# A change to a kernel

A Trainium2 kernel in raw Bass. Each change is traced through the code before it is run; then its result is given, and at the end why.

## The inputs

From the reference program:

~~~python
D_MODEL = 1024
BATCH = 1
SEQ = 1024
DEPTH = 1
DEC_BATCH = 8
DEC_SEQ = 8
PAST_LEN = 2048
PAGE_SIZE = 128
MIX_WIDTH = D_MODEL
DA_WIDTH = MIX_WIDTH // 2
DA_HEAD_DIM = 64
DA_HEADS = DA_WIDTH // (2 * DA_HEAD_DIM)
HG_WIDTH = MIX_WIDTH - DA_WIDTH
HG_EXPAND = 128
HG_HEADS = HG_WIDTH // HG_EXPAND
HG_DV = HG_WIDTH // HG_HEADS
HG_CHUNK = 64
Q_BLOCK = 128
N_GROUPS = 4
EXPERTS_PER_GROUP = 4
N_EXPERTS = N_GROUPS * EXPERTS_PER_GROUP
TOP_K_INNER = 2
EXPERT_FF = D_MODEL // 4
IN_COLS = 3 * DA_WIDTH + 4 * HG_WIDTH
EPS = 1e-6
NEG_INF = -1e30
kernel_name = "hymba_diffattn_hgrn2_hiermoe_step"
~~~

The reference program's inputs, by name, type and shape:

~~~text
x_prompt: float32 [1, 1024, 1024]
x_sample: float32 [8, 8, 1024]
cache_k: float32 [1, 160, 128, 4, 128]
cache_v: float32 [1, 160, 128, 4, 128]
state_hgrn: float32 [1, 8, 4, 128, 128]
page_table: int32 [8, 16]
norm1_w: float32 [1, 1024]
w_in: float32 [1, 1024, 3584]
q_norm_w: float32 [1, 64]
k_norm_w: float32 [1, 64]
lambda_q1: float32 [1, 64]
lambda_k1: float32 [1, 64]
lambda_q2: float32 [1, 64]
lambda_k2: float32 [1, 64]
subln_w: float32 [1, 128]
hg_lb: float32 [2, 512]
hg_norm_w: float32 [1, 128]
w_out: float32 [1, 1024, 1024]
norm2_w: float32 [1, 1024]
w_router_grp: float32 [1, 1024, 4]
b_router_grp: float32 [1, 4]
w_router_exp: float32 [1, 1024, 16]
b_router_exp: float32 [1, 16]
w_gate: float32 [1, 16, 1024, 256]
w_up: float32 [1, 16, 1024, 256]
w_down: float32 [1, 16, 256, 1024]
~~~

## The kernel

This version passes the check below. Parts that the changes do not touch are left out, as marked.

~~~python
from contextlib import ExitStack
import concourse.bass as bass
from concourse import mybir
F32 = mybir.dt.float32
I32 = mybir.dt.int32
U8 = mybir.dt.uint8
ALU = mybir.AluOpType
ACT = mybir.ActivationFunctionType
AX = mybir.AxisListType
D = 1024
KD = D // 128
SEQ = 1024
NT = SEQ // 128
DB, DS = 8, 8
NS = DB * DS
TOK = SEQ + NS
TILES = NT + 1
GROUPS = [(0, 384), (384, 384), (768, 320)]
HEADS = 4
PAGE = 128
PAGES = 16
PG = 4
NPG = PAGES // PG
NE, NG, EG = 16, 4, 4
# ... lines 25 to 37 left out
class Steps:
    def __init__(self, eng, sem):
        self.eng, self.sem, self.n, self.turn, self.per = eng, sem, 0, 0, 0
    def __call__(self, ins):
        ins.then_inc(self.sem, 1)
        self.n += 1
    def wait(self):
        self.eng.wait_ge(self.sem, self.turn * self.per + self.n)
    def begin(self, turn, per):
        self.turn, self.per, self.start = turn, per, self.n
# ... lines 48 to 58 left out
        sb = lambda n, s, dt=F32: ctx.enter_context(nc.sbuf_tensor(n, s, dt))
        m.ident = sb("ident", [128, 128])
# ... lines 61 to 80 left out
        m.ps = ctx.enter_context(nc.psum_tensor("ps", [128, 8, 512], F32))
# ... lines 82 to 99 left out
    sb = lambda n, s, dt=F32: ctx.enter_context(nc.sbuf_tensor(n, s, dt))
    made = []
    def sem(n):
        made.append(ctx.enter_context(nc.semaphore(n)))
        return made[-1]
    sem.made = made
# ... lines 106 to 111 left out
def norm_phase(nc, a, m):
    with ExitStack() as ctx:
        sb, sem = scope(nc, ctx)
# ... lines 115 to 150 left out
        def _(pool):
# ... lines 152 to 156 left out
            step.wait()
# ... lines 158 to 161 left out
            step.wait()
            step(pool.memset(m.halves[0:64, 0:64], 1.0 / 64))
            step.wait()
            step(pool.memset(m.halves[64:128, 64:128], 1.0 / 64))
            step.wait()
        POOL_ALL = 11
        @block.sync
        def _(sp):
# ... lines 170 to 185 left out
        def _(act):
            step = Steps(act, act_step)
            def scale_tile(t, u, n, turn):
                act.wait_ge(x_in[u], turn * 16 + 16)
                step(act.activation(junk[0:n, :], xb[0:n, u, :], ACT.Square, accum_out=ss[0:n, u:u + 1]))
                step.wait()
                step(act.activation(rs[0:n, u:u + 1], ss[0:n, u:u + 1], ACT.Ln, scale=1.0 / D, bias=m.eps[0:n, :]))
                step.wait()
                step(act.activation(rs[0:n, u:u + 1], rs[0:n, u:u + 1], ACT.Exp, scale=-0.5))
                step.wait()
                if not isinstance(t, int) or t >= 2:
                    act.wait_ge(transposed, (t - 1) * 2)
                act.activation(xs[0:n, u, :], xb[0:n, u, :], ACT.Copy, scale=rs[0:n, u:u + 1]).then_inc(xs_ready, 1)
# ... lines 199 to 212 left out
        def _(pe):
# ... lines 214 to 231 left out
        def _(dve):
# ... lines 233 to 240 left out
            step.wait()
# ... lines 242 to 244 left out
            step.wait()
            dve.sem_inc(small, 1)
# ... lines 247 to 260 left out
            step.wait()
            step(dve.tensor_scalar(m.coef[:, 1:2], prod[:, 0, 0:1], LAM_INIT, None, ALU.subtract))
            step(dve.reciprocal(hm[:, :], hs[:, :]))
            step.wait()
            step(dve.tensor_tensor(m.lb[:, :], hb[:, 0, :], hm[:, :], ALU.mult))
            step.wait()
            step(dve.tensor_scalar(m.lb1[:, :], m.lb[:, :], -1.0, 1.0, ALU.mult, ALU.add))
            step.wait()
def attention_phase(nc, a, out, m):
    w_in_d = a.w_in[0, :, :].rearrange("(k p) c -> p k c", p=128)
    with ExitStack() as ctx:
        sb, sem = scope(nc, ctx)
# ... lines 273 to 277 left out
        P = sb("a_P", [128, 2, SEQ])
        A = sb("a_A", [128, SEQ])
        AT = sb("a_AT", [128, SEQ])
# ... lines 281 to 294 left out
        kt_done, kt_ready = sem("a_kt_done"), sem("a_kt_ready")
        stored = sem("a_stored")
        saved = sem("a_saved")
        scored, max_ready, exp_done = sem("a_scored"), sem("a_max_ready"), sem("a_exp_done")
        a_ready, at_done, at_ready, av_done = sem("a_a_ready"), sem("a_at_done"), sem("a_at_ready"), sem("a_av_done")
# ... lines 300 to 306 left out
        def _(sp):
# ... lines 308 to 311 left out
            sp.sem_inc(stored, 1)
            with sp.Fori(0, HEADS) as h:
                for n, w in enumerate((wq, wk, wv)):
                    sp.wait_ge(projected[n] if n < 2 else v8_done, h + 1)
                    sp.dma_start(w[:, :, :], w_in_d[:, :, bass.ds(h * 128 + n * 512, 128)]).then_inc(w_in[n], 16)
# ... lines 317 to 319 left out
                sp.wait_ge(kt_ready, h + 1)
# ... lines 321 to 324 left out
        def _(pool):
            for s in old_sems:
                pool.sem_clear(s)
            pool.sem_inc(saved, 1)
# ... lines 329 to 339 left out
        def _(pe):
# ... lines 341 to 356 left out
            for s in (*projected, v8_done, at_done):
                pe.sem_inc(s, 1)
            with pe.Fori(0, HEADS) as h:
# ... lines 360 to 378 left out
                last.then_inc(kt_done, 1)
                pe.wait_ge(kt_ready, h + 1)
                def score(i):
                    L = (i + 1) * 128
                    for mm in range(2):
                        if i:
                            pe.wait_ge(exp_done, h * 16 + 2 * i - 1 + mm)
                        for c in range(0, L, 512):
                            w0 = min(512, L - c)
                            last = pe.matmul(m.ps[:, 2 * mm + c // 512, 0:w0],
                                             qT[64 * mm:64 * mm + 64, i * 128:i * 128 + 128],
                                             kT[64 * mm:64 * mm + 64, c:c + w0], start=True, stop=True)
                        last.then_inc(scored, 1)
                score(0)
                for i in range(NT):
# ... lines 394 to 396 left out
                    if i:
                        pe.wait_ge(at_ready, h * NT + i)
# ... lines 399 to 401 left out
                    last.then_inc(at_done, 1)
                    pe.wait_ge(at_ready, h * NT + i + 1)
# ... lines 404 to 406 left out
                    last.then_inc(av_done, 1)
# ... lines 408 to 412 left out
        def _(act):
            step = Steps(act, act_step)
            act.sem_inc(o_read, 1)
            load_ln_exp(nc, act)
            with act.Fori(0, HEADS) as h:
                step.begin(h, 2)
                for n, (z, s, banks) in enumerate(((zq, sq, (0, 1, 2)), (zk, sk, (3, 4, 5)))):
                    act.wait_ge(projected[n], h + 1 + 1)
                    for (c0, w0), b in zip(GROUPS, banks):
                        act.activation(z[:, c0:c0 + w0], m.ps[:, b, 0:w0], ACT.Copy)
                        last = act.activation(s[:, c0:c0 + w0], m.ps[:, b, 0:w0], ACT.Square)
                    last.then_inc(squared[n], 1)
                for n, (rr, banks) in enumerate(((rq, (0, 1, 2)), (rk, (3, 4, 5)))):
# ... lines 426 to 431 left out
                def exps(i):
                    L = (i + 1) * 128
                    for mm in range(2):
                        act.wait_ge(max_ready, h * 16 + 2 * i + mm + 1)
                        act.activation(P[:, mm, 0:L], flat[:, 1024 * mm:1024 * mm + L], ACT.Exp,
                                       bias=nmx[:, mm:mm + 1], accum_out=l[:, mm:mm + 1]).then_inc(exp_done, 1)
                exps(0)
                for i in range(NT):
                    act.wait_ge(at_done, h * NT + i + 1 + 1)
                    L = (i + 1) * 128
                    act.activation(AT[:, 0:L], flat[:, 2048:2048 + L], ACT.Copy).then_inc(at_ready, 1)
                    if i + 1 < NT:
                        exps(i + 1)
                act.wait_ge(av_done, h * NT + NT)
                act.wait_ge(head_done, h + 1)
                for g in range(2):
                    step(act.activation(oT[:, g * 512:g * 512 + 512], m.ps[:, 6 + g, :], ACT.Copy))
# ... lines 449 to 458 left out
        def _(dve):
            step = Steps(dve, dve_step)
            dve.sem_inc(head_done, 1)
            with dve.Fori(0, HEADS) as h:
                step.begin(h, 44)
# ... lines 464 to 474 left out
                dve.wait_ge(kt_done, h + 1)
                for g in range(2):
                    step(dve.tensor_copy(kt[:, 4 * g:4 * g + 4, :], m.ps[:, 3 + g, :].rearrange("p (t e) -> p t e", t=4)))
                dve.tensor_copy(kt[0:NS, NT, :], m.ps[0:NS, 5, 0:128]).then_inc(kt_ready, 1)
                def maxes(i):
                    L = (i + 1) * 128
                    for mm in range(2):
                        dve.wait_ge(scored, h * 16 + 2 * i + mm + 1)
                        d = flat[:, 1024 * mm + L - 128:1024 * mm + L]
                        step(dve.tensor_tensor(d, d, m.causal[:, :], ALU.add))
                        step.wait()
# ... lines 486 to 488 left out
                for i in range(NT):
                    L = (i + 1) * 128
                    dve.wait_ge(exp_done, h * 16 + 2 * i + 2)
                    step(dve.reciprocal(r[:, :], l[:, :]))
                    step.wait()
                    step(dve.tensor_tensor(r[:, :], r[:, :], m.coef[:, :], ALU.mult))
                    step.wait()
                    dve.wait_ge(at_done, h * NT + i + 1)
                    step(dve.tensor_scalar(A[:, 0:L], P[:, 0, 0:L], r[:, 0:1], None, ALU.mult))
                    step.wait()
                    dve.scalar_tensor_tensor(A[:, 0:L], P[:, 1, 0:L], r[:, 1:2], A[:, 0:L],
# ... lines 500 to 506 left out
def hgrn_phase(nc, a, out, m):
# ... lines 508 to 512 left out
    with ExitStack() as ctx:
        sb, sem = scope(nc, ctx)
# ... lines 515 to 521 left out
        bmask = sb("h_bmask", [NS, DB])
# ... lines 523 to 525 left out
        E = sb("h_E", [128, 2, TOK])
        X = sb("h_X", [128, 2, TOK])
        AT = sb("h_AT", [128, TILES, 128])
        v = sb("h_v", [128, TILES, 128])
        ket = sb("h_ket", [128, TILES, 128])
        eB = sb("h_eB", [128, NT + DB])
        S = sb("h_S", [128, NT + 1, 128])
        Ss = sb("h_Ss", [128, DB, 128])
        Sn = sb("h_Sn", [128, DB, 128])
        vblk = sb("h_vblk", [NS, DB, 128])
# ... lines 536 to 542 left out
        sub_done, exp_done, x_ready, level_done, level_read = (sem(f"h_{n}") for n in (
            "sub_done", "exp_done", "x_ready", "level_done", "level_read"))
# ... lines 545 to 550 left out
        gate, gate_pool = sem("h_gate"), sem("h_gate_pool")
# ... lines 552 to 563 left out
        def _(sp):
            state = a.state_hgrn[0, :, :, :, :].rearrange("b h k v -> h k b v")
            new = out.hgrn_sample[0, :, :, :, :].rearrange("b h k v -> h k b v")
            sp.sem_inc(stored, 1)
            with sp.Fori(0, HEADS) as h:
                for n in ORDER:
                    sp.wait_ge(v8_done if n == "v" else projected[n], h + 1)
                    sp.dma_start(w[n][:, :, :], w_in_d[:, :, bass.ds(h * 128 + FIRST[n], 128)]).then_inc(w_in[n], 16)
# ... lines 572 to 578 left out
        def _(pool):
# ... lines 580 to 587 left out
            pool.memset(keep[:, SEQ:TOK].rearrange("p (n c) -> p n c", c=DS)[:, :, 0:1], 0.0).then_inc(iota_done, 1)
            with pool.Fori(0, HEADS) as h:
                pool.wait_ge(o_done, h + 1)
                pool.sem_inc(gate_pool, 1)
                pool.memset(AT[:, :, :], 0.0).then_inc(at_zero, 1)
# ... lines 593 to 597 left out
                for lv in range(LEVELS):
                    u = lv % 2
                    pool.wait_ge(exp_done, h * LEVELS + lv + 1)
                    if lv >= 2:
                        pool.wait_ge(level_done, h * NL + lv - 1)
                    ke, _, _ = halves(kk, lv)
                    _, qo, _ = halves(q, lv)
                    ee, eo, _ = halves(E[:, u, :], lv)
                    xe, xo, _ = halves(X[:, u, :], lv)
# ... lines 607 to 609 left out
        def _(pe):
# ... lines 611 to 621 left out
            for s in (*projected.values(), v8_done, o_done):
                pe.sem_inc(s, 1)
            with pe.Fori(0, HEADS) as h:
# ... lines 625 to 640 left out
                for t in range(TILES):
                    last = pe.transpose(flat[0:rows(t), (3072 + t * 128 if t < NT else 2560):(3200 + t * 128 if t < NT else 2688)],
                                        kd[:, cols(t)], m.ident[:, :])
# ... lines 644 to 672 left out
                for t in range(NT):
                    o = flat[:, t * 128:t * 128 + 128]
                    pe.matmul(o, S[:, t, :], qe[:, cols(t)], start=True, stop=False)
                    pe.matmul(o, v[:, t, :], AT[:, t, :], start=False, stop=True)
                for n in range(DB):
                    pe.matmul(m.ps[:, 2, n * DS:n * DS + DS], Ss[:, n, :], qe[:, SEQ + n * DS:SEQ + n * DS + DS],
                              start=(n == 0), stop=False, skip_group_check=True)
                last = pe.matmul(m.ps[:, 2, 0:NS], v[0:NS, NT, :], AT[0:NS, NT, 0:NS], start=False, stop=True,
# ... lines 681 to 687 left out
        def _(act):
            OG = ((0, 0, 512), (1, 512, 512), (2, 1024, NS))
            act.sem_inc(o_read, 1)
            with act.Fori(0, HEADS) as h:
# ... lines 692 to 704 left out
                bs = b[:, SEQ:TOK].rearrange("p (n c) -> p n c", c=DS)[:, :, DS - 1:DS]
                act.activation(eB[:, 0:NT].unsqueeze(2), bp, ACT.Exp)
                act.activation(eB[:, NT:NT + DB].unsqueeze(2), bs, ACT.Exp)
# ... lines 708 to 710 left out
                for lv in range(LEVELS):
                    wd = TOK if lv < SAMPLE_LEVELS else SEQ
                    act.wait_ge(sub_done, h * LEVELS + lv + 1)
                    act.activation(E[:, lv % 2, 0:wd], E[:, lv % 2, 0:wd], ACT.Exp).then_inc(exp_done, 1)
                act.wait_ge(o_done, h + 1 + 1)
                act.wait_ge(head_done, h + 1)
                for bk, s0, n0 in OG:
                    act.activation(oT[:, s0:s0 + n0], m.ps[:, bk, 0:n0], ACT.Copy)
# ... lines 719 to 721 left out
                for bk, (_, s0, n0) in zip((3, 6, 7), OG):
# ... lines 723 to 727 left out
        def _(dve):
# ... lines 729 to 733 left out
            setup.wait()
            setup(dve.tensor_scalar(sh[:, :], si[:, :], 3, None, ALU.logical_shift_right))
            setup.wait()
            setup(dve.tensor_tensor(bmask[:, :], sh[0:NS, 0:DB], ti[0:NS, 0:DB], ALU.is_equal))
            setup.wait()
            for lv in range(LEVELS):
                setup(dve.tensor_scalar(sh[:, :], xi[:, :], lv, None, ALU.logical_shift_right))
                setup.wait()
                setup(dve.scalar_tensor_tensor(mask[:, lv, :], sh[:, :], 1, gt[:, :], ALU.is_equal, ALU.mult))
                setup.wait()
            step = Steps(dve, dve_step)
            dve.sem_inc(head_done, 1)
            dve.sem_inc(mixed, 1)
            with dve.Fori(0, HEADS) as h:
                step.begin(h, 19)
                dve.wait_ge(sig["f"], h + 1)
                step(dve.tensor_scalar(f[:, :], f[:, :], m.lb1[:, bass.ds(h, 1)], m.lb[:, bass.ds(h, 1)], ALU.mult, ALU.add))
                step.wait()
                dve.sem_inc(f_ready, 1)
# ... lines 753 to 756 left out
                for c0, c1, c in ((0, SEQ, 128), (SEQ, TOK, DS)):
# ... lines 758 to 761 left out
                def subs(lv):
# ... lines 763 to 765 left out
                    ee, eo, _ = halves(E[:, lv % 2, :], lv)
                    dve.tensor_tensor(ee, br, be, ALU.subtract)
                    dve.tensor_tensor(eo, bo, br, ALU.subtract).then_inc(sub_done, 1)
                def collect(lv):
                    dve.wait_ge(level_done, h * NL + lv + 1)
                    if lv:
                        dve.wait_ge(level_read, h * NL + lv)
                    dve.sem_inc(gate, 1)
                    u = lv % 2
                    mk = mask[:, lv, :].unsqueeze(1).to_broadcast([128, 4, 128])
                    for g2 in range(2):
                        last = dve.copy_predicated(AT[:, 4 * g2:4 * g2 + 4, :], mk,
                                                   m.ps[:, 2 * u + g2, :].rearrange("p (t n) -> p t n", t=4))
                    if lv in SL:
                        last = dve.copy_predicated(AT[0:NS, NT, 0:NS], mask[0:NS, lv, 0:NS], m.ps[0:NS, 4 + u, 0:NS])
                    last.then_inc(level_read, 1)
# ... lines 782 to 797 left out
                step.wait()
                dve.tensor_tensor(vblk[:, :, :], v[0:NS, NT, :].unsqueeze(1).to_broadcast([NS, DB, 128]),
                                  bmask[:, :].unsqueeze(2).to_broadcast([NS, DB, 128]), ALU.mult).then_inc(v8_ready, 1)
# ... lines 801 to 805 left out
                collect(0)
# ... lines 807 to 810 left out
                for t in range(NT):
                    ins = dve.scalar_tensor_tensor(S[:, t + 1, :], S[:, t, :], eB[:, t:t + 1],
                                                   flat[:, 3072 + t * 128:3200 + t * 128], ALU.mult, ALU.add)
                    step(ins)
                    step.wait()
                dve.sem_inc(s_ready, 1)
                for lv in range(1, NL):
                    collect(lv)
# ... lines 819 to 822 left out
                for n in range(DB):
                    step(dve.scalar_tensor_tensor(Sn[:, n, :], Ss[:, n, :], eB[:, NT + n:NT + n + 1],
                                                  flat[:, 2048 + n * 128:2176 + n * 128], ALU.mult, ALU.add))
                step.wait()
                dve.sem_inc(s_ready, 1)
                dve.wait_ge(ro_ready, h + 1)
                dve.scalar_tensor_tensor(oT[:, :], oT[:, :], m.hgw[:, :], ro[:, :], ALU.mult, ALU.mult).then_inc(head_done, 1)
                dve.wait_ge(head_done, h + 1 + 1)
                dve.tensor_tensor(m.mixT[:, bass.ds(h + HEADS, 1), :].squeeze(1), oT[:, :], g[:, :], ALU.mult).then_inc(mixed, 1)
                step.end(HEADS)
def decode_phase(nc, a, out, m):
    KEYS = PAGES * PAGE
    with ExitStack() as ctx:
        sb, sem = scope(nc, ctx)
        pt = sb("d_pt", [1, DB * PAGES], I32)
        K = sb("d_K", [128, 2, PG, 512])
        V = sb("d_V", [128, 2, PAGES, 512])
        Vn = sb("d_Vn", [DS, 2, 512])
        sN = sb("d_sN", [128, DS])
        KT = sb("d_KT", [128, 2, HEADS, PG * PAGE])
# ... lines 843 to 850 stand in the diff
        C = sb("d_C", [128, 2, 32])
        cmask = sb("d_cmask", [128, DS])
        pr = sb("d_pr", [128, 1], I32)
        tq = sb("d_tq", [128, 1], I32)
        tk = sb("d_tk", [128, DS], I32)
        tqf = sb("d_tqf", [128, 1])
        mx = sb("d_mx", [128, 2])
        nmx = sb("d_nmx", [128, 1])
        l = sb("d_l", [128, 2])
        r = sb("d_r", [128, 1])
        oS = sb("d_oS", [128, HEADS, NS])
        so = sb("d_so", [128, HEADS, NS])
        ro = sb("d_ro", [128, HEADS, NS])
        gate = sem("d_gate")
# ... lines 865 to 877 stand in the diff
        block = ctx.enter_context(nc.Block())
# ... lines 879 to 885 stand in the diff
            with eng.Fori(0, DB // 2 - 1) as i:
                unit(i * 2 + 1, 1, i)
                unit(i * 2 + 2, 0, i)
            unit(DB - 1, 1, DB // 2 - 1)
        @block.sync
# ... lines 891 to 911 stand in the diff
            with sp.Fori(1, DB // 2) as i:
                for u in range(2):
                    load(i * 2 + u, u, False)
        @block.gpsimd
        def _(pool):
            pool.memset(pat0[:, :], 0.0).then_inc(iota_done, 1)
            pool.memset(pat1[:, :], 0.0).then_inc(iota_done, 1)
            pool.iota(pr[:, :], [[0, 1]], base=0, channel_multiplier=1).then_inc(iota_done, 1)
            pool.iota(tk[:, :], [[1, DS]], base=0, channel_multiplier=0).then_inc(iota_done, 1)
            pool.wait_ge(iota_done, 4)
            for p, base in ((pat0, 0), (pat1, -DS)):
                v = p[:, :].rearrange("p (h t) -> p h t", h=HEADS)
                pool.affine_select(out=v, in_=v, compare_op=ALU.not_equal, fill=1.0, base=base,
# ... lines 925 to 997 stand in the diff
            mean = m.ps[:, 0, 0:HEADS * NS].rearrange("p (h t) -> p h t", h=HEADS)
            act.activation(ro[:, :, :], mean, ACT.Ln, bias=m.eps[:, :]).then_inc(o_read, 1)
            act.wait_ge(o_read, 1)
            act.activation(ro[:, :, :], ro[:, :, :], ACT.Exp, scale=-0.5).then_inc(ro_ready, 1)
        @block.vector
        def _(dve):
            setup = Steps(dve, setup_step)
            dve.wait_ge(iota_done, 6)
            setup(dve.tensor_scalar(tq[:, :], pr[:, :], DS - 1, None, ALU.bitwise_and))
            setup(dve.scalar_tensor_tensor(pat[:, :], pat1[:, :], m.coef[:, 1:2], pat0[:, :], ALU.mult, ALU.add))
            setup.wait()
            setup(dve.tensor_copy(tqf[:, :], tq[:, :]))
            setup.wait()
# ... lines 1011 to 1058 stand in the diff
def mix_phase(nc, a, m):
    NR = NG + NE
    with ExitStack() as ctx:
        sb, sem = scope(nc, ctx)
        wo = sb("m_wo", [128, KD, D])
        wr = sb("m_wr", [128, KD, NR])
        br = sb("m_br", [128, NR])
        xb = sb("m_xb", [128, 2, D])
        hs = sb("m_hs", [128, 2, D])
        ss = sb("m_ss", [128, 2])
        LG = sb("m_LG", [128, TILES, NR])
        place = sb("m_place", [128, TILES, EG])
        gm, gz, tm, v1, v2, w1, w2 = (sb(f"m_{n}", [128, TILES]) for n in ("gm", "gz", "tm", "v1", "v2", "w1", "w2"))
        t4, ohg, oh1, oh2, es, ge = (sb(f"m_{n}", [128, TILES, EG]) for n in ("t4", "ohg", "oh1", "oh2", "es", "ge"))
# ... lines 1073 to 1075 left out
        before = sb("m_before", [128, 128])
# ... lines 1077 to 1094 left out
        shifted, exp_done, v_diff, exp2_done = (sem(f"m_{n}") for n in ("shifted", "exp_done", "v_diff", "exp2_done"))
# ... lines 1096 to 1104 left out
        def _(sp):
# ... lines 1106 to 1131 left out
        def _(pool):
            step = Steps(pool, pool_step)
            def do(ins):
                step(ins)
                step.wait()
            do(pool.memset(LG[:, :, :], 0.0))
            for e in range(EG):
                do(pool.memset(place[:, :, e:e + 1], float(EG - e)))
# ... lines 1140 to 1152 left out
            for p in (m.pos1, m.pos2):
                for t in range(TILES):
                    n = rows(t)
                    pool.indirect_dma_start(m.slot_rows, bass.IndirectOffsetOnAxis(ap=p[0:n, t:t + 1], axis=0),
# ... lines 1157 to 1160 left out
        def _(pe):
            def project(t):
                u, n = t % 2, rows(t)
                for b in range(2):
# ... lines 1165 to 1168 left out
                    for k in range(KD):
                        ins = pe.matmul(m.ps[0:n, 2 * u + b, :], m.mixT[:, k, cols(t)], wo[:, k, b * 512:b * 512 + 512],
                                        start=(k == 0), stop=(k == KD - 1))
                    ins.then_inc(mixed, 1)
            def route(t):
                u, n = t % 2, rows(t)
                pe.wait_ge(hs_ready, t + 1)
                for b in range(2):
                    if t >= 1:
                        pe.wait_ge(evacuated, 2 * (t - 1) + b + 1)
                    for c in range(4):
                        k = 4 * b + c
                        ins = pe.transpose(m.ps[:, 4 + b, c * 128:c * 128 + n], hs[0:n, u, k * 128:k * 128 + 128],
                                           m.ident[0:n, 0:n])
                    ins.then_inc(transposed, 1)
# ... lines 1184 to 1188 left out
                for k in range(KD):
                    ins = pe.matmul(m.ps[0:n, 6 + u, 0:NR], m.xT[:, k, cols(t)], wr[:, k, :],
                                    start=(k == 0), stop=(k == KD - 1))
                ins.then_inc(routed, 1)
# ... lines 1193 to 1197 left out
            def turn_rows():
                pe.wait_ge(rows_in, 16)
                pe.transpose(m.ps[:, 2, 0:SLOTS], rows_t[:, :], m.ident[0:SLOTS, 0:SLOTS]).then_inc(rows_done, 1)
# ... lines 1201 to 1208 left out
        def _(act):
            load_ln_exp(nc, act)
            step = Steps(act, act_step)
            for t in range(TILES):
# ... lines 1213 to 1218 left out
                step.wait()
                step(act.activation(ss[0:n, u:u + 1], ss[0:n, u:u + 1], ACT.Ln, scale=1.0 / D, bias=m.eps[0:n, :]))
                step.wait()
                step(act.activation(ss[0:n, u:u + 1], ss[0:n, u:u + 1], ACT.Exp, scale=-0.5))
                step.wait()
                act.activation(hs[0:n, u, :], m.Y[0:n, t, :], ACT.Copy, scale=ss[0:n, u:u + 1]).then_inc(hs_ready, 1)
            act.wait_ge(shifted, 1)
            act.activation(t4[:, :, :], t4[:, :, :], ACT.Exp).then_inc(exp_done, 1)
# ... lines 1227 to 1229 left out
        def _(dve):
# ... lines 1231 to 1255 left out
            def do(ins):
                step(ins)
                step.wait()
            def first_max(oh, x, mx):
                do(dve.tensor_reduce(mx[:, :], x, AX.X, ALU.max))
                do(dve.tensor_tensor(oh[:, :, :], x, wide(mx), ALU.is_equal))
                do(dve.tensor_tensor(oh[:, :, :], oh[:, :, :], place[:, :, :], ALU.mult))
                do(dve.tensor_reduce(tm[:, :], oh[:, :, :], AX.X, ALU.max))
                do(dve.tensor_tensor(oh[:, :, :], place[:, :, :], wide(tm), ALU.is_equal))
# ... lines 1265 to 1267 left out
            dve.sem_inc(shifted, 1)
            dve.wait_ge(exp_done, 1)
# ... lines 1270 to 1278 left out
            dve.sem_inc(v_diff, 1)
# ... lines 1280 to 1290 left out
            dve.sem_inc(sel_ready, 1)
# ... lines 1292 to 1304 left out
            for n, (s, p) in enumerate(((sel1, m.pos1), (sel2, m.pos2))):
# ... lines 1306 to 1308 left out
            dve.sem_inc(pos_ready, 1)
# ... lines 1310 to 1320 left out
def moe_phase(nc, a, out, m):
    FC = FF // 128
    EW = KD * 2 * FF
    with ExitStack() as ctx:
        sb, sem = scope(nc, ctx)
# ... lines 1326 to 1354 left out
        def _(sp):
# ... lines 1356 to 1359 left out
            def landed(r, turn):
                sp.wait_ge(w_in[r], turn * 48 + 48)
                sp.sem_inc(w_ready, 1)
            def replace(e, r, turn):
                tiles = sp.value_load(m.cum[0:1, bass.ds(e - RING, 1)], min_val=0, max_val=SLOTS)
# ... lines 1365 to 1377 left out
        def _(pool):
            def gather(i, u, turn):
                if turn is not None:
                    pool.wait_ge(x_in[u], turn * 16)
                    pool.wait_ge(x_turned, i - 1)
                pool.tensor_copy(idx[:, u:u + 1], m.slot_tok[:, bass.ds(i, 1)]).then_inc(idx_ready, 1)
                pool.wait_ge(idx_ready, i + 1)
                pool.sem_inc(pool_gate, 1)
                pool.indirect_dma_start(xg[:, u, :], None, m.hn_rows,
                                        bass.IndirectOffsetOnAxis(ap=idx[:, u:u + 1], axis=0)).then_inc(x_in[u], 16)
# ... lines 1388 to 1394 left out
            for t in range(TILES):
# ... lines 1396 to 1398 left out
                for j, p in enumerate((m.pos1, m.pos2)):
                    pool.indirect_dma_start(back[0:n, s, j, :], None, m.expert_rows,
                                            bass.IndirectOffsetOnAxis(ap=p[0:n, t:t + 1], axis=0)).then_inc(back_in[s], 16)
        @block.tensor
        def _(pe):
            def turn_x(i, u, turn):
                pe.wait_ge(x_in[u], turn * 16 + 16)
                if not (isinstance(i, int) and i == 0):
                    pe.wait_ge(xt_ready, i)
                for k in range(KD):
                    ins = pe.transpose(m.ps[:, k // 4, k % 4 * 128:k % 4 * 128 + 128],
                                       xg[:, u, k * 128:k * 128 + 128], m.ident[:, :])
                ins.then_inc(x_turned, 1)
            def expert_of(i):
                e = pe.value_load(m.tile_expert[0:1, bass.ds(i, 1)], min_val=0, max_val=NE - 1)
                r = pe.value_load(m.tile_ring[0:1, bass.ds(i, 1)], min_val=0, max_val=RING - 1)
                return e, r
            def up(i, u):
# ... lines 1417 to 1419 left out
                for k in range(KD):
                    ins = pe.matmul(m.ps[:, 2 + u, :], xgT[:, u, k, :], up_k[:, bass.ds(r * KD + k, 1), :].squeeze(1),
                                    start=(k == 0), stop=(k == KD - 1))
                ins.then_inc(up_done, 1)
            def down(i, u):
                r = pe.value_load(m.tile_ring[0:1, bass.ds(i, 1)], min_val=0, max_val=RING - 1)
                pe.wait_ge(hid_ready, i + 1)
                for f in range(FC):
                    ins = pe.transpose(m.ps[:, 4 + u, f * 128:f * 128 + 128], hid[:, u, f * 128:f * 128 + 128], m.ident[:, :])
                ins.then_inc(h_turned, 1)
                pe.wait_ge(ht_ready, i + 1)
                if not (isinstance(i, int) and i == 0):
                    pe.wait_ge(o_left, i)
                    pe.wait_ge(o_right, i)
                for b in range(2):
                    for f in range(FC):
                        ins = pe.matmul(m.ps[:, 6 + b, :], hT[:, u, f * 128:f * 128 + 128],
                                        down_w[:, bass.ds(r * FC + f, 1), b * 512:b * 512 + 512].squeeze(1),
                                        start=(f == 0), stop=(f == FC - 1))
                    ins.then_inc(tile_done if b else down_done, 1)
            pe.sem_inc(tile_done, 1)
# ... lines 1441 to 1460 left out
        def _(act):
# ... lines 1462 to 1464 left out
            def rest(i, u, turn):
                act.wait_ge(h_turned, i + 1)
                act.activation(hT[:, u, :], m.ps[:, 4 + u, 0:FF], ACT.Copy).then_inc(ht_ready, 1)
                act.wait_ge(down_done, i + 1)
                if not (isinstance(turn, int) and turn == 0):
                    act.wait_ge(o_stored[u], turn * 16)
                act.activation(oE[:, u, 0:512], m.ps[:, 6, :], ACT.Copy).then_inc(o_left, 1)
                act.wait_ge(o_left, i + 1)
                act.wait_ge(o_right, i + 1)
                act.sem_inc(act_gate, 1)
# ... lines 1475 to 1494 left out
        def _(dve):
            def turn(i, u):
                for b in range(2):
# ... lines 1498 to 1501 left out
                    ins = dve.tensor_tensor(xgT[:, u, 4 * b:4 * b + 4, :], p, wn, ALU.mult)
                ins.then_inc(xt_ready, 1)
# ... lines 1504 to 1560 left out
    for name, shape in _OUTS:
# ... lines 1562 to 1565 left out
~~~

## The check

Each version is built for the chip and then run in the instruction-level simulator with its race detector on. The run must end, and the outputs must be finite and agree with the reference within bounds. A version can fail by a data race, a semaphore race, a deadlock, NaN or inf, wrong values, a read of memory that it has not written, or a refusal by the build. The simulator fills memory that was never written with NaN and refuses most reads of bytes that still belong to an earlier tile.

## Change 1, to the kernel above

~~~diff
--- before.py
+++ after.py
@@ -843,8 +843,9 @@
         qb = sb("d_qb", [128, 2, HEADS, 32])
         kb = sb("d_kb", [128, 2, HEADS, DS])
         P = sb("d_P", [128, 2, KEYS + DS])
-        AT = sb("d_AT", [128, PAGES * 32])
-        ATn = sb("d_ATn", [DS, 32])
+        PT = sb("d_PT", [128, 2, PG * 128])
+        PTn = sb("d_PTn", [DS, 128])
+        O = sb("d_O", [128, 512])
         pat0 = sb("d_pat0", [128, 32])
         pat1 = sb("d_pat1", [128, 32])
         pat = sb("d_pat", [128, 32])
@@ -865,13 +866,12 @@
         pt_in = sem("d_pt_in")
         k_in = [sem("d_k_in0"), sem("d_k_in1")]
         v_in = [sem("d_v_in0"), sem("d_v_in1")]
-        k_used = sem("d_k_used")
         kt_done = sem("d_kt_done")
         kt_ready = [sem("d_kt_ready_even"), sem("d_kt_ready_odd")]
         qb_ready, scored, max_ready, exp_done, c_ready = (sem(f"d_{n}") for n in (
             "qb_ready", "scored", "max_ready", "exp_done", "c_ready"))
-        at_done, at_ready, at_done_lag, av_done, o_ready = (sem(f"d_{n}") for n in (
-            "at_done", "at_ready", "at_done_lag", "av_done", "o_ready"))
+        pt_done, pt_ready, new_done, new_read = (sem(f"d_{n}") for n in ("pt_done", "pt_ready", "new_done", "new_read"))
+        av_done, acc_ready, picked, o_ready = (sem(f"d_{n}") for n in ("av_done", "acc_ready", "picked", "o_ready"))
         o_squared, o_meaned, o_read, ro_ready = (sem(f"d_{n}") for n in ("o_squared", "o_meaned", "o_read", "ro_ready"))
         iota_done, setup_step, dve_step, act_step = (sem(f"d_{n}") for n in (
             "iota_done", "setup_step", "dve_step", "act_step"))
@@ -879,7 +879,7 @@
         flat = m.ps[:, :, :].rearrange("p b n -> p (b n)")
         kc = a.cache_k[0, :, :, :, :].rearrange("n p h e -> n p (h e)")
         vc = a.cache_v[0, :, :, :, :].rearrange("n p h e -> n p (h e)")
-        S_NEW, AT_NEW, OT = m.ps[:, 6, 0:DS], m.ps[0:DS, 4, 0:32], m.ps[:, 5, 0:32]
+        S_NEW, PT_NEW, OT = m.ps[:, 4, 0:DS], m.ps[0:DS, 4, 128:256], m.ps[:, 7, 0:HEADS * DS]
         VROUND = (PAGES + 1) * 16
         def requests(eng, unit):
             unit(0, 0, None)
@@ -891,21 +891,33 @@
         def _(sp):
             sp.dma_start(pt[:, :], a.page_table.rearrange("(o b) n -> o (b n)", o=1)).then_inc(pt_in, 16)
             sp.wait_ge(pt_in, 16)
+            def page_numbers(b, g):
+                _, pages = nc.values_load_multi_w_load_instructions(
+                    pt[0:1, bass.ds(b * PAGES + g * PG, PG)], engines=[mybir.EngineType.SP], min_val=0,
+                    max_val=a.cache_k.shape[1] - 1)
+                return pages
+            def load_keys(b, g, pages, early):
+                if not early or b * NPG + g >= 2:
+                    sp.wait_ge(kt_done, (b * NPG + g - 1) * HEADS)
+                    sp.sem_inc(gate, 1)
+                for j, page in enumerate(pages):
+                    sp.dma_start(K[:, g % 2, j, :], kc[page, :, :]).then_inc(k_in[g % 2], 16)
+            def load_values(u, g, pages):
+                for j, page in enumerate(pages):
+                    sp.dma_start(V[:, u, g * PG + j, :], vc[page, :, :]).then_inc(v_in[u], 16)
             def load(b, u, early):
-                for g in range(NPG):
-                    s = g % 2
-                    _, pages = nc.values_load_multi_w_load_instructions(
-                        pt[0:1, bass.ds(b * PAGES + g * PG, PG)], engines=[mybir.EngineType.SP], min_val=0,
-                        max_val=a.cache_k.shape[1] - 1)
-                    for j, page in enumerate(pages):
-                        if j == 0 and (not early or b * NPG + g >= 2):
-                            sp.wait_ge(k_used, b * NPG + g - 1)
-                            sp.sem_inc(gate, 1)
-                        if j == 0 and g == 0 and not early:
-                            sp.wait_ge(av_done, b - 1)
-                            sp.sem_inc(gate, 1)
-                        sp.dma_start(K[:, s, j, :], kc[page, :, :]).then_inc(k_in[s], 16)
-                        sp.dma_start(V[:, u, g * PG + j, :], vc[page, :, :]).then_inc(v_in[u], 16)
+                pages = [page_numbers(b, g) for g in range(2)]
+                for g in range(2):
+                    load_keys(b, g, pages[g], early)
+                if not early:
+                    sp.wait_ge(av_done, b - 1)
+                    sp.sem_inc(gate, 1)
+                for g in range(2):
+                    load_values(u, g, pages[g])
+                for g in range(2, NPG):
+                    more = page_numbers(b, g)
+                    load_keys(b, g, more, early)
+                    load_values(u, g, more)
                 sp.dma_start(Vn[:, u, :], out.v_sample[0, b, :, :, :].rearrange("t h e -> t (h e)")).then_inc(v_in[u], 16)
             load(0, 0, True)
             load(1, 1, True)
@@ -925,73 +937,122 @@
                                    pattern=[[-32, HEADS], [-1, DS]], channel_multiplier=1).then_inc(iota_done, 1)
         @block.tensor
         def _(pe):
-            def scores(b, u, first):
-                for g in range(NPG):
+            def transpose_keys(b, g, h, first):
+                if h == 0:
                     pe.wait_ge(k_in[g % 2], (b * 2 + g // 2 + 1) * PG * 16)
+                if not (first and g == 0 and h < 2):
+                    pe.wait_ge(kt_ready[h % 2], b * 8 + g * 2 + h // 2)
+                if not first and g == 0 and h == 0:
+                    pe.wait_ge(new_read, b)
+                for j in range(PG):
+                    ins = pe.transpose(m.ps[:, 4 + h % 2, j * 128:j * 128 + 128],
+                                       K[:, g % 2, j, h * 128:h * 128 + 128], m.ident[:, :])
+                ins.then_inc(kt_done, 1)
+            def score(b, u, g, h):
+                pe.wait_ge(kt_ready[h % 2], b * 8 + g * 2 + h // 2 + 1)
+                return pe.matmul(m.ps[32 * h:32 * h + 32, g, :], qb[:, u, h, :], KT[:, g % 2, h, :],
+                                 start=True, stop=True)
+            def transpose_map(b, u, g):
+                if g:
+                    pe.wait_ge(pt_ready, b * NPG + g)
+                else:
+                    pe.wait_ge(exp_done, b + 1)
+                    pe.wait_ge(o_ready, b + 1)
+                for j in range(PG):
+                    p = (g * PG + j) * 128
+                    ins = pe.transpose(m.ps[:, 7, j * 128:j * 128 + 128], P[:, u, p:p + 128], m.ident[:, :])
+                ins.then_inc(pt_done, 1)
+            def values(b, u, g):
+                pe.wait_ge(pt_ready, b * NPG + g + 1)
+                for j in range(PG):
+                    pe.matmul(m.ps[:, 6, :], PT[:, g % 2, j * 128:j * 128 + 128], V[:, u, g * PG + j, :],
+                              start=(g == 0 and j == 0), stop=False)
+            def new_values(b, u):
+                pe.wait_ge(new_read, b + 2)
+                pe.matmul(m.ps[:, 6, :], PTn[:, :], Vn[:, u, :], start=False, stop=True).then_inc(av_done, 1)
+            def pick(b, u):
+                pe.wait_ge(acc_ready, b + 1)
+                pe.wait_ge(c_ready, b + 1)
+                for h in range(HEADS):
+                    ins = pe.matmul(m.ps[:, 7, h * DS:h * DS + DS], O[:, h * 128:h * 128 + 128],
+                                    C[:, u, h * DS:h * DS + DS], start=True, stop=True)
+                ins.then_inc(picked, 1)
+            def unit(b, u, i):
+                last = isinstance(b, int) and b == DB - 1
+                pe.wait_ge(qb_ready, b + 1)
+                if i is not None:
+                    pe.wait_ge(exp_done, b)
+                for g in range(1, NPG):
                     for h in range(HEADS):
-                        if not (first and g == 0 and h < 2):
-                            pe.wait_ge(kt_ready[h % 2], b * 8 + g * 2 + h // 2)
-                        if g == 0 and h == 1 and not first:
-                            pe.wait_ge(o_ready, b)
-                        for j in range(PG):
-                            ins = pe.transpose(m.ps[:, 4 + h % 2, j * 128:j * 128 + 128],
-                                               K[:, g % 2, j, h * 128:h * 128 + 128], m.ident[:, :])
-                        ins.then_inc(kt_done, 1)
-                    if g == 0:
-                        pe.wait_ge(qb_ready, b + 1)
-                        if not first:
-                            pe.wait_ge(exp_done, b)
-                    for p in range(2):
-                        pe.wait_ge(kt_ready[p], b * 8 + g * 2 + 2)
-                    for h in range(HEADS):
-                        ins = pe.matmul(m.ps[32 * h:32 * h + 32, g, :], qb[:, u, h, :], KT[:, g % 2, h, :],
-                                        start=True, stop=True)
-                    ins.then_inc(k_used, 1)
+                        transpose_keys(b, g, h, i is None)
+                        score(b, u, g - 1, h)
+                    if i is not None:
+                        if g == 1:
+                            pe.wait_ge(v_in[1 - u], i * VROUND + VROUND)
+                        else:
+                            values(b - 1, 1 - u, g - 2)
+                        transpose_map(b - 1, 1 - u, g - 1)
                 for h in range(HEADS):
-                    ins = pe.matmul(m.ps[32 * h:32 * h + 32, 6, 0:DS], qb[:, u, h, :],
+                    score(b, u, NPG - 1, h)
+                for h in range(HEADS):
+                    ins = pe.matmul(m.ps[32 * h:32 * h + 32, 4, 0:DS], qb[:, u, h, :],
                                     kb[:, u, h, :], start=True, stop=True)
                 ins.then_inc(scored, 1)
-            def values(b, u, i):
-                pe.wait_ge(c_ready, b + 1)
-                pe.wait_ge(at_ready, b + 1)
-                for j in range(PAGES):
-                    pe.matmul(m.ps[:, 7, j * 32:j * 32 + 32], P[:, u, j * 128:j * 128 + 128], C[:, u, :],
-                              start=True, stop=True)
-                pe.matmul(AT_NEW, P[:, u, KEYS:KEYS + DS], C[:, u, :], start=True, stop=True).then_inc(at_done, 1)
-                pe.wait_ge(v_in[u], i * VROUND + VROUND)
-                pe.wait_ge(at_ready, b + 2)
-                for h in range(HEADS):
-                    o = m.ps[:, 5, h * DS:h * DS + DS]
-                    for j in range(PAGES):
-                        pe.matmul(o, V[:, u, j, h * 128:h * 128 + 128],
-                                  AT[:, j * 32 + h * DS:j * 32 + h * DS + DS], start=(j == 0), stop=False)
-                    ins = pe.matmul(o, Vn[:, u, h * 128:h * 128 + 128], ATn[:, h * DS:h * DS + DS],
-                                    start=False, stop=True)
-                ins.then_inc(av_done, 1)
-            def unit(b, u, i):
-                scores(b, u, i is None)
                 if i is not None:
-                    values(b - 1, 1 - u, i)
+                    pe.transpose(PT_NEW, P[:, 1 - u, KEYS:KEYS + DS], m.ident[:, :]).then_inc(new_done, 1)
+                    values(b - 1, 1 - u, 2)
+                    transpose_map(b - 1, 1 - u, 3)
+                if not last:
+                    for h in range(2):
+                        transpose_keys(b + 1, 0, h, False)
+                if i is not None:
+                    values(b - 1, 1 - u, 3)
+                    new_values(b - 1, 1 - u)
+                if not last:
+                    for h in range(2, HEADS):
+                        transpose_keys(b + 1, 0, h, False)
+                if i is not None:
+                    pick(b - 1, 1 - u)
+            for h in range(HEADS):
+                transpose_keys(0, 0, h, True)
             requests(pe, unit)
-            values(DB - 1, 1, DB // 2 - 1)
+            pe.wait_ge(v_in[1], DB // 2 * VROUND)
+            pe.wait_ge(new_read, DB)
+            pe.wait_ge(exp_done, DB)
+            pe.transpose(PT_NEW, P[:, 1, KEYS:KEYS + DS], m.ident[:, :]).then_inc(new_done, 1)
+            for g in range(NPG):
+                transpose_map(DB - 1, 1, g)
+                values(DB - 1, 1, g)
+            new_values(DB - 1, 1)
+            pick(DB - 1, 1)
             pe.wait_ge(o_squared, 1)
             pe.matmul(m.ps[:, 0, 0:HEADS * NS], m.ones[:, :], so[:, :, :].rearrange("p h t -> p (h t)"),
                       start=True, stop=True).then_inc(o_meaned, 1)
         @block.scalar
         def _(act):
             load_ln_exp(nc, act)
+            def keys(b, g):
+                for h in (1, 3):
+                    act.wait_ge(kt_done, b * 16 + g * 4 + h + 1)
+                    act.activation(KT[:, g % 2, h, :], m.ps[:, 5, :], ACT.Copy).then_inc(kt_ready[1], 1)
+            def map_out(b, g):
+                act.wait_ge(pt_done, b * NPG + g + 1)
+                act.activation(PT[:, g % 2, :], m.ps[:, 7, :], ACT.Copy).then_inc(pt_ready, 1)
             def unit(b, u, i):
-                for g in range(NPG):
-                    for h in (1, 3):
-                        act.wait_ge(kt_done, b * 16 + g * 4 + h + 1)
-                        act.activation(KT[:, g % 2, h, :], m.ps[:, 5, :], ACT.Copy).then_inc(kt_ready[1], 1)
+                for g in range(1, NPG):
+                    keys(b, g)
+                    if i is not None and g >= 2:
+                        map_out(b - 1, g - 1)
                 act.wait_ge(max_ready, b + 1)
-                if i is not None:
-                    act.wait_ge(at_done_lag, b)
                 act.activation(P[:, u, 0:KEYS], flat[:, 0:KEYS], ACT.Exp, bias=nmx[:, :], accum_out=l[:, 0:1])
                 act.activation(P[:, u, KEYS:KEYS + DS], sN[:, :], ACT.Exp, bias=nmx[:, :],
                                accum_out=l[:, 1:2]).then_inc(exp_done, 1)
+                if not (isinstance(b, int) and b == DB - 1):
+                    keys(b + 1, 0)
+            keys(0, 0)
             requests(act, unit)
+            for g in (1, 2):
+                map_out(DB - 1, g)
             act.wait_ge(o_ready, DB + 1)
             act.activation(so[:, :, :], oS[:, :, :], ACT.Square).then_inc(o_squared, 1)
             act.wait_ge(o_meaned, 1)
@@ -1011,48 +1072,73 @@
             setup(dve.tensor_scalar(cmask[:, :], tk[:, :], tqf[:, :], NEG, ALU.is_gt, ALU.mult))
             setup.wait()
             dve.sem_inc(o_ready, 1)
-            dve.sem_inc(at_ready, 1)
-            dve.sem_inc(at_done_lag, 1)
             step = Steps(dve, dve_step)
-            def unit(b, u, i):
-                if not isinstance(b, int) or b >= 2:
-                    dve.wait_ge(scored, b - 1)
+            def keys(b, g):
+                for h in (0, 2):
+                    dve.wait_ge(kt_done, b * 16 + g * 4 + h + 1)
+                    dve.tensor_copy(KT[:, g % 2, h, :], m.ps[:, 4, :]).then_inc(kt_ready[0], 1)
+            def queries(b, u):
                 dve.tensor_copy(kb[:, u, :, :], m.kS[:, :, bass.ds(b * DS, DS)])
                 dve.tensor_copy(qb[:, u, :, :], m.qbd[:, :, bass.ds(b, 1), :].squeeze(2)).then_inc(qb_ready, 1)
-                for g in range(NPG):
-                    for h in (0, 2):
-                        dve.wait_ge(kt_done, b * 16 + g * 4 + h + 1)
-                        dve.tensor_copy(KT[:, g % 2, h, :], m.ps[:, 4, :]).then_inc(kt_ready[0], 1)
+            def map_out(b, g):
+                dve.wait_ge(pt_done, b * NPG + g + 1)
+                dve.tensor_copy(PT[:, g % 2, :], m.ps[:, 7, :]).then_inc(pt_ready, 1)
+            def new_map(b):
+                dve.wait_ge(new_done, b + 1)
+                dve.tensor_copy(PTn[:, :], PT_NEW).then_inc(new_read, 1)
+            def collect(b):
+                dve.wait_ge(av_done, b + 1)
+                dve.tensor_copy(O[:, :], m.ps[:, 6, :]).then_inc(acc_ready, 1)
+            def unit(b, u, i):
+                last = isinstance(b, int) and b == DB - 1
+                for g in range(1, NPG):
+                    keys(b, g)
+                    if i is not None and g == 1:
+                        map_out(b - 1, 0)
                 dve.wait_ge(scored, b + 1)
+                if i is not None:
+                    dve.wait_ge(new_done, b)
                 step(dve.tensor_tensor(sN[:, :], S_NEW, cmask[:, :], ALU.add))
+                if i is not None:
+                    new_map(b - 1)
+                step.wait()
+                if i is None:
+                    dve.sem_inc(new_read, 1)
                 step(dve.tensor_reduce(mx[:, 0:1], flat[:, 0:KEYS], AX.X, ALU.max))
-                step.wait()
                 step(dve.tensor_reduce(mx[:, 1:2], sN[:, :], AX.X, ALU.max))
                 step.wait()
                 dve.tensor_reduce(nmx[:, :], mx[:, :], AX.X, ALU.max, negate=True).then_inc(max_ready, 1)
                 if i is not None:
-                    collect(b - 1)
+                    map_out(b - 1, 3)
+                if not last:
+                    queries(b + 1, 1 - u)
+                    keys(b + 1, 0)
                 dve.wait_ge(exp_done, b + 1)
                 step(dve.tensor_tensor(r[:, :], l[:, 0:1], l[:, 1:2], ALU.add))
                 step.wait()
                 step(dve.reciprocal(r[:, :], r[:, :]))
                 step.wait()
                 dve.tensor_scalar(C[:, u, :], pat[:, :], r[:, :], None, ALU.mult).then_inc(c_ready, 1)
-            def collect(b):
-                dve.wait_ge(at_done, b + 1)
-                step(dve.tensor_copy(AT[:, :], m.ps[:, 7, :]))
-                dve.tensor_copy(ATn[:, :], AT_NEW).then_inc(at_ready, 1)
-                dve.sem_inc(at_done_lag, 1)
-                dve.wait_ge(av_done, b + 1)
+                if i is not None:
+                    collect(b - 1)
+                    place(b - 1)
+            def place(b):
+                dve.wait_ge(picked, b + 1)
                 dve.tensor_copy(oS[:, :, bass.ds(b * DS, DS)], OT.rearrange("p (h t) -> p h t", h=HEADS)).then_inc(o_ready, 1)
+            queries(0, 0)
+            keys(0, 0)
             unit(0, 0, None)
             with dve.Fori(0, DB // 2 - 1) as i:
-                step.begin(i, 12)
+                step.begin(i, 10)
                 unit(i * 2 + 1, 1, i)
                 unit(i * 2 + 2, 0, i)
                 step.end(DB // 2 - 1)
             unit(DB - 1, 1, DB // 2 - 1)
+            new_map(DB - 1)
+            map_out(DB - 1, 0)
+            map_out(DB - 1, 3)
             collect(DB - 1)
+            place(DB - 1)
             dve.wait_ge(ro_ready, 1)
             dve.scalar_tensor_tensor(m.mixT[:, 0:HEADS, SEQ:TOK], oS[:, :, :], m.subw[:, :], ro[:, :, :],
                                      ALU.mult, ALU.mult)
~~~

### Trace

1. The diff, hunk by hunk.
 - Buffers: `AT`/`ATn` go; `PT` [128,2,512], `PTn` [8,128] and `O` [128,512] come.
 - Semaphores: `k_used`, `at_done`, `at_ready`, `at_done_lag` go; `pt_done`, `pt_ready`, `new_done`, `new_read`, `acc_ready`, `picked` come.
 - Views: `S_NEW` moves to bank 4 columns 0:8, `PT_NEW` is bank 4 columns 128:256 on partitions 0:8, and `OT` moves to bank 7.
 - SP: keys of groups 0 and 1 load before the `av_done` wait; K slots are released by `kt_done`.
 - PE: a pipeline of key transposes, scores, map transposes, value sums in bank 6, and a pick through C.
 - ACT: odd key copies, maps 1 and 2, the exps. DVE: even key copies, maps 0 and 3, maxima, `PTn`, `O`, `oS`; period 12 becomes 10.

2. Space. Growth is 4096+512+2048−2048−128 = 4480 B per partition. The decode buffers come to about 128 KiB, but the tensors under `m` are on lines left out, so the total cannot be formed.

3. K slots. `sp.wait_ge(kt_done, (b * NPG + g - 1) * HEADS)`: group n=4b+g reuses the slot of n−2, whose four transposes end at (n−1)·4. n=2 waits for 4, n=4 for 12, n=31 for 120. The score reads KT, not K, so dropping `k_used` loses nothing. Can `k_in` be met by a later group's DMA? Group n+2 is issued after group n's transposes, which follow PE's wait for the full 64·round.

4. Does SP order starve PE? In load(2), keys (2,0) need 28, which is group (1,2) in unit 1; keys (2,1) need 32. Only then comes `sp.wait_ge(av_done, b - 1)`, 1, given by unit 1's `new_values(0)`. Before that point PE needs only keys (2,0), for heads 0 and 1, already issued. Keys (1,2) and (1,3) need 20 and 24, met by unit 0's lookahead and unit 1. Load(7) wants `av_done` 6, from unit 6. No cycle. V slot u is overwritten only after values(b−2) finished.

5. `v_in`. Unit 1 waits `v_in[0]` for 272, unit 2 waits `v_in[1]` for 272, unit 7 waits `v_in[0]` for 1088, the tail `v_in[1]` for 1088. Each is a whole round of 17 DMAs, and the next round sits behind `av_done`.

6. KT and its copies. Transpose (0,0,2) waits `kt_ready[0]` 1; (0,1,0) waits 2; (1,0,0) waits 8; (7,3,3) waits `kt_ready[1]` 63. KT slot g%2 is rewritten after transpose g, which PE issues after score(g−2) of that head: score(b,2,h) precedes the lookahead (b+1,0,h). The Trainium skill's TensorE page states that matmuls start and complete in program order, so `kt_done` covers the earlier score.

7. Bank 4, the shared one. Can `S_NEW` overwrite keys not yet copied? `score(b, u, NPG - 1, h)` for h=2 waits `kt_ready[0]` 8b+8, so all even copies are out. Next, PE writes `PT_NEW` while DVE may read `S_NEW`: the same bank in quadrant 0, which the Trainium skill's PSUM page calls an error even at other columns. DVE has `dve.wait_ge(new_done, b)` before `sN`, so it reads after that transpose. The following bank 4 write is key transpose (b+1,0,0), with `pe.wait_ge(new_read, b)`, called with b+1. `new_read` is 1 after unit 0's `sem_inc` (behind `step.wait()`), 2 after unit 1's `new_map(0)`, and b+1 after unit b. In unit 3 the wait is for 4, and only `new_map(2)`, queued behind `sN` on DVE's FIFO, supplies it. The tail waits for 8 before `PT_NEW`, and `new_values(7)` for 9, from the last `new_map`. Closed. `PT_NEW` clears written bits, not the `S_NEW` data.

8. Bank 7 and PT. `transpose_map(b,0)` waits `o_ready` b+1: one initial increment plus place(b−1). Maps 1 to 3 wait for the previous copy. Both DVE and ACT raise `pt_ready`; can a wait be met by the wrong one? Copy g+1 waits for `pt_done` of transpose g+1, which PE issues only after `pt_ready` reached 4b+g+1, so increments form one chain: 1, 2, 3, 4 for b=0. Between batches, values(b−1,3) waits for 4b. PT slot 0 is refilled by map 2 after values(0), slot 1 by map 3 after values(1). `pick` writes bank 7 after values(3), hence after copy 3.

9. Bank 6 and O. `start=(g == 0 and j == 0)` opens the sum, the other 15 products and `new_values` add; nothing else writes bank 6. Values(b−1,0) in unit b comes after pick(b−2), which waited `acc_ready` b−1, so the bank was read. O is rewritten after `av_done` b, behind pick(b−2) in PE order. `PTn` is rewritten after `new_done`, also behind `new_values(b−2)`.

10. P, C, qb. Exp(b) rewrites slot u, last read by the transposes of b−2 in unit b−1; `max_ready` follows `scored` of unit b, so they are done. PE's `exp_done` b guards banks 0 to 3 before score(b,0) and P before `PT_NEW`. C slot u is rewritten in unit b after `place(b−2)` waited `picked`. `queries(b+1,1-u)` comes after `scored` b+1, so scores of b−1 no longer read the slot; it serves batches 0 to 7 in bounds.

11. Cross-engine cycles, unit 3. DVE needs `new_done` 3: PE's transpose needs only `exp_done` 3, taken at unit start. PE values(2,2) needs ACT map 2, which precedes ACT's exp. DVE gives `max_ready`, then map 3, then keys (4,0). PE issues transposes of heads 0 and 1, then values(2,3), whose copy DVE makes before those keys. Heads 2 and 3 need key copies only. Unit 7 skips the lookahead on all three engines; the tail's maps are 0 and 3 on DVE and 1 and 2 on ACT, and `o_ready` reaches 9.

12. Step count. Per unit: `sN`, two maxima, add, reciprocal = 5; two units give `step.begin(i, 10)`. The mx reductions sit behind `step.wait()` on `sN`, `nmx` behind the next.

13. Arithmetic and operands. `PT` block j holds keys (4g+j)·128 by rows, matching score columns and `V[:, u, g * PG + j, :]`. O[row, 512] contracted with C picks rows 32h+t and 32h+8+t for head h columns, the old result in another association. Unused rows hold finite exponentials and meet zeros in C. Matmul outputs are at most 512 fp32, the copies leave PSUM through ACT and DVE, and K=8 operands both start at partition 0.

14. Weighing. No fault was met; the space total is the one open quantity. The riskiest new access is `S_NEW` beside `PT_NEW` in bank 4, closed by `dve.wait_ge(new_done, b)` and the `new_read` wait before the next key transpose. The forecast is a pass.

Verdict before the run: it passes the check (chance of passing: 82 in 100).

### Result

The version passed the check.

## Why change 1 passed

A near version failed with a data race:

~~~text
PsumBankConflict: PSUM bank conflict (core 0): DVE READ(ps) and the earlier PE WRITE(ps) both use PSUM bank 4, partitions 0-31, and nothing orders them: the earlier instruction is PE instruction #2229 and engine DVE is only synchronized with PE instructions through #2228.
Prior Instruction I-3629 :  PE Matmult out=[dt.float32@ps_set+2176:[[4096, 8], [1, 128]]] in=[dt.float32@ident_set:[[128, 128], [1, 128]], dt.float32@d_P_set+2048:[[4112, 128], [1, 8]]] start_tensor_calc=True stop_tensor_calc=True is_transpose=True tile_size=(128, 32) tile_position=(0, 0)  update:S[d_new_done]++1
[cut]
~~~

From that version to this one (the hunks that bear on the fault; one other is left out):

~~~diff
--- before.py
+++ after.py
@@ -1085,4 +1097,6 @@
                         map_out(b - 1, 0)
                 dve.wait_ge(scored, b + 1)
+                if i is not None:
+                    dve.wait_ge(new_done, b)
                 step(dve.tensor_tensor(sN[:, :], S_NEW, cmask[:, :], ALU.add))
                 if i is not None:
~~~

The place most open to breaking is PSUM bank 4. It holds the even heads' key transposes, `S_NEW` (columns 0:8, all quadrants) and `PT_NEW` (columns 128:256, partitions 0:8). After the matmul that raises `scored`, PE goes straight on to the transpose into `PT_NEW`. A DVE wait on `scored` alone therefore leaves that write unordered with the read of `S_NEW`.

The line that prevents this is `dve.wait_ge(new_done, b)`, placed before `step(dve.tensor_tensor(sN[:, :], S_NEW, cmask[:, :], ALU.add))`. The next write to the bank is a key transpose, held by `pe.wait_ge(new_read, b)`, or after the last unit the tail's transpose into `PT_NEW`, held by `pe.wait_ge(new_read, DB)`.

The near version lacks this wait. Its message names PE Matmult I-3629 with `is_transpose=True`, output `ps_set+2176` (4·512 + 128, the start of `PT_NEW`), input `d_P_set+2048` (slot 0 at `KEYS`) and an update of `d_new_done`. Slot 0 means an even batch, so this is likely batch 0's transpose in unit 1, the first of them. DVE is synchronized only through #2228, likely the last `S_NEW` matmul, one before #2229. The DVE read is printed only as `DVE READ(ps)`; likely it is the `sN` add.

The rule is stated by the message (bank 4, partitions 0-31) and by the Trainium skill's PSUM page, which forbids two engines on one bank and quadrant at once even at disjoint columns. The reordered SP loads do not touch PSUM.

The trace in hindsight. The forecast was right. Step 7 decided it: it asked about this very pair of accesses, named bank 4 and quadrant 0, and closed the doubt with the `new_done` wait, then followed `new_read` through 1, 2, 4, 8 and 9, which recount correctly. The near version's run confirms that this wait was needed.



Step 13's claim that the unused rows stay finite rested on `m.qbd`, whose filling is on left-out lines. Step 2 left the space total open for the same reason. The result settles both for this check: the build found room, and the outputs were finite and within bounds. The simulator pass settles nothing about the chip, where this version was not run.

To carry over. When a change puts a second PE output into a PSUM bank that DVE reads, check that DVE waits for the last PE write issued into that bank and quadrant, not only for the write of the columns it reads, and that the next PE write waits for the read.
